# A change to a kernel

A Trainium2 kernel in Tile for eight cores. Each change is traced through the code before it is run; then its result is given, and at the end why.

## The inputs

From the reference program:

~~~python
D_MODEL = 1024
BATCH = 1
SEQ = 512
DEPTH = 2
GRID_W = 64
CTX_LEN = 256
Q_BLOCK = 128
ROPE_BASE = 10000.0
LN_EPS = 1e-6
MLA_HEADS = 6
MLA_NOPE = 64
MLA_ROPE = 32
MLA_V = 64
MLA_Q_RANK = 256
MLA_KV_RANK = 128
DIFF_HEADS = 4
DIFF_DIM = 48
DIFF_V = 2 * DIFF_DIM
HY_CH = 256
HY_ORDER = 2
HY_BANDS = 16
HY_EMB = 1 + 2 * HY_BANDS
HY_FILTER_HIDDEN = 64
HY_TARGET = 1e-2
HY_FAST_DECAY_PCT = 0.3
HY_SLOW_DECAY_PCT = 1.5
HY_MIN_RATE = -math.log(HY_TARGET) / HY_SLOW_DECAY_PCT
HY_MAX_RATE = -math.log(HY_TARGET) / HY_FAST_DECAY_PCT
D_FF = 4 * D_MODEL
N_MOD = 6
D_MIX = MLA_HEADS * MLA_V + DIFF_HEADS * DIFF_V + HY_CH
IN_MLA = MLA_Q_RANK + MLA_KV_RANK + MLA_ROPE
IN_DIFF = 2 * DIFF_HEADS * 2 * DIFF_DIM + DIFF_HEADS * DIFF_V
IN_HY = (HY_ORDER + 1) * HY_CH
D_IN = IN_MLA + IN_DIFF + IN_HY
kernel_name = 'hybrid_mla_diffattn_hyena_dit'
F32 = jnp.float32
~~~

The reference program's inputs, by name, type and shape, before any split over the cores:

~~~text
x: bfloat16 [1, 512, 1024]
c: bfloat16 [1, 1024]
ctx: bfloat16 [1, 256, 1024]
c_ctx: bfloat16 [1024]
w_mod: bfloat16 [2, 1024, 6144]
b_mod: bfloat16 [2, 6144]
w_in: bfloat16 [2, 1024, 2336]
mla_q_norm: bfloat16 [2, 256]
w_q_up: bfloat16 [2, 256, 576]
mla_kv_norm: bfloat16 [2, 128]
w_kv_up: bfloat16 [2, 128, 768]
diff_lambda: bfloat16 [2, 4, 48]
diff_subln: bfloat16 [2, 96]
hy_conv_w: bfloat16 [2, 3, 768]
hy_conv_b: bfloat16 [2, 768]
hy_fw1: bfloat16 [2, 33, 64]
hy_fb1: bfloat16 [2, 64]
hy_fw2: bfloat16 [2, 64, 64]
hy_fb2: bfloat16 [2, 64]
hy_fw3: bfloat16 [2, 64, 1024]
hy_fb3: bfloat16 [2, 1024]
hy_bias: bfloat16 [2, 2, 256]
w_out: bfloat16 [2, 1024, 1024]
b_out: bfloat16 [2, 1024]
ln1_g: bfloat16 [2, 1024]
ln1_b: bfloat16 [2, 1024]
w_ff1: bfloat16 [2, 1024, 4096]
b_ff1: bfloat16 [2, 4096]
w_ff2: bfloat16 [2, 4096, 1024]
b_ff2: bfloat16 [2, 1024]
ln2_g: bfloat16 [2, 1024]
ln2_b: bfloat16 [2, 1024]
~~~

## The kernel

This version passes the check below. Parts that the changes do not touch are left out, as marked.

~~~python
import math
import ml_dtypes
import numpy as np
import concourse.bass as bass
from concourse import mybir
BF = mybir.dt.bfloat16
F32 = mybir.dt.float32
AF = mybir.ActivationFunctionType
AL = mybir.AluOpType
AX = mybir.AxisListType
G8 = [list(range(8))]
ALPHA = 4.0 ** 0.25
EPS = 1e-6
# ... lines 14 to 31 left out
def _tables():
    T = {}
# ... lines 34 to 65 left out
    for base in (0, 64):
        for d in range(48):
            half, i, second = d // 24, (d % 24) % 12, (d % 24) >= 12
            ang = pos[half] * inv12[i]
            cs[base + d] = np.cos(ang)
            sn[base + d] = np.sin(ang)
            if second:
                pm[base + d - 12, base + d] = 1.0
            else:
                pm[base + d + 12, base + d] = -1.0
# ... lines 76 to 81 left out
    for r in range(8):
        for tt in range(64):
            for half, p in enumerate((r, tt)):
                ang = p * inv8
                for s2 in range(2):
                    sl = slice(half * 16 + s2 * 8, half * 16 + s2 * 8 + 8)
# ... lines 88 to 95 left out
def kernel(tc, ins, outs):
    nc = tc.nc
    V, S, P, T = nc.vector, nc.scalar, nc.gpsimd, nc.tensor
# ... lines 99 to 103 left out
    ):
# ... lines 105 to 107 left out
        unit = ["A"]
        def psum(shape=(128, 512), dt=F32):
            return pa.tile(list(shape), dt, name=unit[0], tag="A")
# ... lines 111 to 113 left out
        def st(shape, dt=BF, name=None, tag=None):
            _n[0] += 1
            nm = name or ("t%d" % _n[0])
            return sb.tile(list(shape), dt, name=nm, tag=tag or nm)
        def mm(out, lhsT, rhs, start, stop):
            lastmm[0] = T.matmul(out, lhsT=lhsT, rhs=rhs, start=start, stop=stop)
# ... lines 120 to 137 left out
        XS, CS = slice(0, 64), slice(64, 96)
        SL = (XS, CS)
        TN = (64, 32)
# ... lines 141 to 178 left out
        P.memset(wsl[:, :, 48:64], 0.0)
# ... lines 180 to 204 left out
        fw3b = st([128, 4, 32], name="fw3b")
        win = st([128, 6, 2, 32], F32, name="win")
        f3v = ins["hy_fw3"][:].rearrange("l k (o c) -> (l k) o c", o=4)
        fb3b = st([1, 2, 4, 32], name="fb3b")
# ... lines 209 to 214 left out
        X = K()
        def load_first():
            load_sl_d(0)
            load_mla_up(0)
            dma(out=fw3b[:], in_=f3v[:, :, bass.ds(pid * 32, 32)])
            dma(out=fb3b[:], in_=ins["hy_fb3"][:].rearrange("l (o c) -> l o c", o=4)[:, :, bass.ds(pid * 32, 32)].unsqueeze(0))
# ... lines 221 to 228 left out
        def load_dftu():
            X.dftxu = st([128, 2, 4, 512], name="dftxu", tag="w_ff2")
            for a in range(2):
                dma(out=X.dftxu[:, a], in_=tabs["dftx"][:, 2 + a])
        def load_dft():
            X.dftx = st([128, 2, 4, 512], name="dftx")
            for a in range(2):
                dma(out=X.dftx[:, a], in_=tabs["dftx"][:, a])
            X.dftc = st([128, 4, 2, 256], name="dftc")
            dma(out=X.dftc[:], in_=tabs["dftc"][:])
        def load_mod():
            X.lamr = st([128, 2, 4, 48], name="lamr")
            dma(out=X.lamr[:], in_=ins["diff_lambda"][:].partition_broadcast(128))
            X.prow = st([96, 128], name="prow")
            for i, nm in enumerate(["b_out", "ln1_g", "ln1_b", "ln2_g", "ln2_b", "b_ff2"]):
                dma(out=X.prow[16 * i:16 * i + 16, :], in_=ins[nm][:].rearrange("l (k p) -> (l k) p", p=128))
            X.wmB0 = load_wm(0, 2048, 512, "wmB0")
        def load_mod1():
            X.wmA1 = load_wm(1, 0, 256, "wmA")
            X.wmB1 = load_wm(1, 2048, 512, "wmB1")
        def load_out(l):
            w = W[l]
            w.om = st([128, 3, 1024], name="w_om")
            w.od = st([96, 4, 1024], name="w_od")
            w.oh = st([128, 2, 1024], name="w_oh")
            dma(out=w.om[:], in_=ins["w_out"][l][0:384].rearrange("(k p) f -> p k f", p=128))
            for r in range(8):
                dma(out=w.oh[16 * r:16 * r + 16], in_=ins["w_out"][l][768 + 32 * r:800 + 32 * r].rearrange("(j c) f -> c j f", c=16))
            dma(out=w.od[:], in_=ins["w_out"][l][384:768].rearrange("(k p) f -> p k f", p=96))
        def load_ff1(l):
            w = W[l]
            w.ff1 = st([128, 8, 512], name="w_ff1")
            for a in range(2):
                dma(out=w.ff1[:, :, 256 * a:256 * a + 256], in_=ins["w_ff1"][l].rearrange("(k p) f -> p k f", p=128)[:, :, 256 * a:256 * a + 256])
        def load_ff2(l):
            w = W[l]
            w.ff2 = st([128, 4, 1024], name="w_ff2")
            for a in range(2):
                dma(out=w.ff2[:, :, 512 * a:512 * a + 512], in_=ins["w_ff2"][l].rearrange("(k p) f -> p k f", p=128)[:, :, 512 * a:512 * a + 512])
        avg = st([128, 128], name="avg")
        V.memset(avg[:], 1.0 / 1024)
        ones = st([128, 128], name="ones")
# ... lines 271 to 278 stand in the diff
        V.memset(on256[:], 1.0 / 256)
        avg96 = st([96, 96], name="avg96")
        V.memset(avg96[:], 1.0 / 96)
        def transpose_to(dst, src, n_in):
            ps = psumb()
            cols = src.shape[1]
            T.transpose(ps[0:cols, 0:n_in], src, ident[0:n_in, 0:n_in])
            V.tensor_copy(out=dst, in_=ps[0:cols, 0:n_in])
        def gather(every, mine):
            with tc.collective(replica_groups=G8, shared_outs=[every], sems=1) as cc:
                inc = cc.remote_dma_broadcast_einops(every, mine, remote_sem=cc.sems[0], repeat="R p f -> S p R f")
                cc.wait_inc(cc.sems[0], inc, acquire=[every])
        def gather_tokens(own, j):
            t = st([128, 8, 8 * TN[j]], tag=("hallx", "hallc")[j])
            with tc.collective(replica_groups=G8, shared_outs=[t[:]], sems=1) as cc:
                inc = cc.remote_dma_broadcast_einops(t[:].rearrange("p k (r t) -> p k r t", r=8), own[:, :, SL[j]], remote_sem=cc.sems[0], repeat="R p k t -> S p k R t")
                cc.wait_inc(cc.sems[0], inc, acquire=[t[:]])
            return t
        sT = st([128, 2, 8], name="sT")
        ps = psumb()
        T.transpose(ps[:, 0:16], crow[:], ident[0:16, 0:16])
        ce = st([128, 16], F32, name="ce")
        S.activation(out=ce[:], in_=ps[:, 0:16], func=AF.Exp, scale=-1.0)
        V.tensor_scalar_add(ce[:], ce[:], 1.0)
        V.reciprocal(out=ce[:], in_=ce[:])
        V.tensor_tensor(out=sT[:].rearrange("p a b -> p (a b)"), in0=ps[:, 0:16], in1=ce[:], op=AL.mult)
# ... lines 305 to 318 left out
        MOD = [st([128, 48, 2], F32, name="MOD%d" % l) for l in range(2)]
        def modfin(l, every, off, lo, n):
            V.tensor_tensor(
                out=MOD[l][:, lo:lo + n, :].rearrange("p (r m) c -> p r m c", r=8),
                in0=every[:, :, off:off + n // 4].rearrange("p r (m c) -> p r m c", c=2),
                in1=bc(bm[:, 48 * l + lo:48 * l + lo + n].rearrange("p (r m) -> p r m", r=8).unsqueeze(3), [128, 8, n // 8, 2]), op=AL.add)
        def f32t(nm, j):
            return st([128, 8, TN[j]], F32, tag="%s%d" % (nm, j))
        def ln_norm(j, y, yb, in_psum=False, split=False):
            N = TN[j]
            yield
            ps = psum()
            for k in range(8):
                mm(ps[:, 0:2 * N], avg[:], yb[:, k].rearrange("p a t -> p (a t)"), k == 0, k == 7)
            msq = st([128, N], F32, tag="ln_msq%d" % j)
            S.activation(out=msq[:], in_=ps[:, 0:N], func=AF.Square)
            var = st([128, N], F32, tag="ln_var%d" % j)
            V.tensor_tensor(out=var[:], in0=ps[:, N:2 * N], in1=msq[:], op=AL.subtract)
            last = V.tensor_scalar(out=var[:], in0=var[:], scalar1=0.0, scalar2=EPS, op0=AL.max, op1=AL.add)
            S.activation(out=var[:], in_=var[:], func=AF.Ln)
            rs = st([128, N], F32, tag="ln_rs%d" % j)
            lnexp[0] = S.activation(out=rs[:], in_=var[:], func=AF.Exp, scale=-0.5)
            mu = ps[:, 0:N]
            if in_psum:
                mu = st([128, N], F32, tag="ln_mu%d" % j)[:]
                S.activation(out=mu, in_=ps[:, 0:N], func=AF.Copy)
# ... lines 345 to 347 left out
            with tc.issue_after(last.ins):
                if in_psum:
                    for a in range(2):
                        V.tensor_tensor(out=d[:, 4 * a:4 * a + 4], in0=y[a], in1=bc(mu.unsqueeze(1), [128, 4, N]), op=AL.subtract)
                else:
                    V.tensor_tensor(out=d[:], in0=y, in1=bc(mu.unsqueeze(1), [128, 8, N]), op=AL.subtract)
            if split:
                yield
            lnlast[0] = V.tensor_tensor(out=d[:], in0=d[:], in1=bc(rs[:].unsqueeze(1), [128, 8, N]), op=AL.mult)
            return d
        lnexp, lnlast = [None], [None]
        def affine(out, n, sc, bi, half=None, onact=(1, 5, 7)):
            for k in range(8) if half is None else range(4 * half, 4 * half + 4):
                if k in onact:
                    alast[0] = S.activation(out=out[:, k], in_=n[:, k], func=AF.Identity, scale=sc(k), bias=bi(k))
                else:
                    vlast[0] = V.tensor_scalar(out=out[:, k], in0=n[:, k], scalar1=sc(k), scalar2=bi(k), op0=AL.mult, op1=AL.add)
        alast, vlast = [None], [None]
        def stat_rows(j, y, yb, a):
            sl = slice(4 * a, 4 * a + 4)
            S.activation(out=yb[:, sl, 1, :], in_=y, func=AF.Square)
# ... lines 369 to 382 left out
        def run(gens, order, keep=()):
            for nm in order.split():
                if nm in gens:
                    unit[0] = nm + "_"
                    try:
                        next(gens[nm])
                    except StopIteration:
                        del gens[nm]
            for nm in list(gens):
                if nm not in keep:
                    unit[0] = nm + "_"
                    drain(gens.pop(nm))
# ... lines 395 to 397 left out
        for j in range(2):
            ps = psumb()
            N = TN[j]
            for k in range(8):
                T.transpose(ps[:, N * k:N * k + N], xtok[SL[j], 128 * k:128 * k + 128], ident[SL[j], SL[j]])
            pvs.append(ps[:, 0:8 * N].rearrange("p (k t) -> p k t", k=8))
            S.activation(out=yb[j][:, :, 1, :], in_=pvs[j], func=AF.Square)
# ... lines 405 to 442 left out
        P.tensor_copy(out=ident32[:], in_=ident[:])
# ... lines 444 to 447 left out
        P.memset(fw2[:], 0.0)
        for l in range(2):
            P.tensor_copy(out=fw2[64 * l:64 * l + 64, 64 * l:64 * l + 64], in_=fw2b[64 * l:64 * l + 64, :])
        SF = K()
        FS = ((0, 512), (512, 256))
        def sin_feats():
            S.preload_act_table_set("trig_and_small")
            for stg in range(2):
                u = st([128, 768], F32, tag="ckt32")
                nn = st([128, 768], F32, tag="f_nn")
                h = st([128, 768], F32, name="f_h%d" % stg, tag=("f_h1" if stg else "ckt32"))
                for lo, n in FS:
                    sl = slice(lo, lo + n)
                    ps = psum()
                    if stg == 0:
                        mm(ps[:, 0:n], fw1b[:].rearrange("p a b -> p (a b)"), emb[:, sl], True, True)
                    else:
                        mm(ps[:, 0:n], fw2[:], SF.h[:, sl], True, True)
                    S.activation(out=u[:, sl], in_=ps[:, 0:n], func=AF.Identity, scale=I2P, bias=fsc[:, stg:stg + 1])
                    V.tensor_scalar(out=nn[:, sl], in0=u[:, sl], scalar1=MAGIC, scalar2=MAGIC, op0=AL.add, op1=AL.subtract)
                    V.tensor_tensor(out=nn[:, sl], in0=nn[:, sl], in1=u[:, sl], op=AL.subtract)
                if stg == 0:
                    transpose_to(hcol[:], hrow[:], 10)
                    transpose_to(qcol[:], qrow[:], 14)
                yield
                for lo, n in FS:
                    S.activation(out=h[:, lo:lo + n], in_=nn[:, lo:lo + n], func=AF.Sin, scale=-6.283185)
# ... lines 475 to 481 stand in the diff
            w.q2n = st([128, 2, 6, 64], name="w_q2n")
            w.q2r = st([128, 2, 6, 32], name="w_q2r")
            for kk in range(2):
                qv = w.qup[:, kk].rearrange("p (h d) -> p h d", d=96)
                V.tensor_scalar_mul(w.q2n[:, kk], qv[:, :, 0:64], qcol[:, 2 * l + kk:2 * l + kk + 1])
                V.tensor_scalar_mul(w.q2r[:, kk], qv[:, :, 64:96], qcol[:, 2 * l + kk:2 * l + kk + 1])
            w.kv2 = st([128, 768], name="w_kv2")
            V.tensor_scalar_mul(w.kv2[:], w.kvup[:], qcol[:, 4 + l:5 + l])
            w.uk = st([128, 3, 128], name="w_uk")
            kv = w.kv2[:].rearrange("p (h d) -> p h d", d=128)
            uk_in = st([128, 6, 64], name="uk_in")
            V.tensor_copy(out=uk_in[:], in_=kv[:, :, 0:64])
            if l:
                V.memset(qrf[32:33, :], 0.0)
                V.memset(qaug[64:65, :], 0.0)
            yield
            ps = psumb()
            for j in range(3):
                T.transpose(ps[:, 128 * j:128 * j + 128], uk_in[:, 2 * j:2 * j + 2, :].rearrange("p a b -> p (a b)"), ident[:])
            V.tensor_copy(out=w.uk[:].rearrange("p a b -> p (a b)"), in_=ps[:, 0:384])
        def prep_hy(l):
            w = W[l]
            li = 0.8 - 0.6 * math.exp(-0.3 * l)
            w.sub = st([96, 1], F32, name="w_sub%d" % l)
            V.tensor_scalar_mul(w.sub[:], hcol[:, 6 + l:7 + l], 1.0 - li)
        def prep_gates(l):
            w = W[l]
            M = MOD[l]
            w.b1 = qcol[:, 6 + 4 * l:10 + 4 * l]
            w.gb = []
            for gi, bi in ((2, 0), (5, 5)):
                g = M[:, 8 * gi:8 * gi + 8, :]
# ... lines 514 to 533 stand in the diff
            ab = st([128, nt, 2, 2, 32], BF, tag="f_ab")
            S.activation(out=ab[:], in_=kw[:], func=AF.Abs)
            sm = st([128, nt, 2, 32], BF, tag="f_s")
            V.tensor_tensor(out=sm[:], in0=kw[:, :, :, 0, :], in1=kw[:, :, :, 1, :], op=AL.add)
            df = st([128, nt, 2, 32], BF, tag="f_d")
            V.tensor_tensor(out=df[:], in0=kw[:, :, :, 0, :], in1=kw[:, :, :, 1, :], op=AL.subtract)
            ps = psum()
            for i in range(nt):
                for d in range(2):
                    mm(ps[:, 0:64], ones[:], ab[:, i, :, d, :], i == 0 and d == 0, i == nt - 1 and d == 1)
            mm(ps[:, 64:128], (on512 if inv == 512 else on256)[:], hbb[:, l].rearrange("p a b -> p (a b)"), True, True)
            rn = st([128, 128], F32, tag="f_rn")
            V.tensor_copy(out=rn[:, 64:128], in_=ps[:, 64:128])
            V.tensor_scalar_mul(rn[:, 0:64], ps[:, 0:64], float(inv))
            V.reciprocal(out=rn[:, 0:64], in_=rn[:, 0:64])
            yield
            dft = dft() if callable(dft) else dft
            KR = st([128, nt, 2, 32], F32, name="KR" + nm)
            KS = st([128, nt, 2, 32], F32, name="KS" + nm)
            for mat, src, dst in ((0, sm, KR), (1, df, KS)):
                ps = psum()
                for f in range(nt):
                    for i in range(nt):
                        mm(ps[:, 64 * f:64 * f + 64], dft[:, mat, i, 128 * f:128 * f + 128], src[:, i].rearrange("p a b -> p (a b)"), i == 0, i == nt - 1)
                V.tensor_tensor(out=dst[:].rearrange("p f o c -> p f (o c)"), in0=ps[:, 0:64 * nt].rearrange("p (f c) -> p f c", c=64),
                                in1=bc(rn[:, 0:64].unsqueeze(1), [128, nt, 64]), op=AL.mult)
            V.tensor_tensor(out=KR[:].rearrange("p f o c -> p f (o c)"), in0=KR[:].rearrange("p f o c -> p f (o c)"),
                            in1=bc(rn[:, 64:128].unsqueeze(1), [128, nt, 64]), op=AL.add)
# ... lines 562 to 564 left out
        P.memset(kaug[:], 0.0)
        P.memset(kaug[64:65, :], 1.0)
        qaug = st([128, 768], name="qaug")
        P.memset(qaug[:], 0.0)
        krx = st([128, 768], name="krx")
        P.memset(krx[:], 0.0)
        qrf = st([128, 576], name="qrf")
        P.memset(qrf[:], 0.0)
        P.memset(krx[32:33, :], 1.0)
        KF = {}
        def residual(l, gi, j, x):
            xb = f32t("xb", j)
            V.scalar_tensor_tensor(out=xb[:], in0=x[:], scalar=ALPHA, in1=bc(W[l].gb[gi][1][:, :, j:j + 1], [128, 8, TN[j]]), op0=AL.mult, op1=AL.add)
            return xb
        def mod_rest():
            modB0 = modpart([X.wmB0], "modB0")
            yield
            modfin(0, modB0, 0, 16, 32)
            transpose_to(pcol[:].rearrange("p a b c -> p (a b c)"), X.prow[:], 96)
            lp = st([128, 2, 2, 48], F32, name="lp")
            V.tensor_tensor(out=lp[:], in0=X.lamr[:, :, 0:4:2, :], in1=X.lamr[:, :, 1:4:2, :], op=AL.mult)
            ls = st([128, 2, 2], F32, name="ls")
            V.reduce_sum(out=ls[:], in_=lp[:], axis=AX.X)
            le = st([128, 2, 2], F32, name="le")
            S.activation(out=le[:], in_=ls[:], func=AF.Exp)
            for ll in range(2):
                li = 0.8 - 0.6 * math.exp(-0.3 * ll)
                V.tensor_scalar(out=nlam[:, ll:ll + 1], in0=le[:, ll, 1:2], scalar1=le[:, ll, 0:1], scalar2=li, op0=AL.subtract, op1=AL.subtract)
# ... lines 593 to 598 left out
        def mod_next():
            modB1 = modpart([X.wmA1, X.wmB1], "modB1")
# ... lines 601 to 606 left out
        nlam = st([128, 2], F32, name="nlam")
        R.hown = hown
        def layer(l, gens):
            w = W[l]
            ctxq = l == 0
            NT = 96 if ctxq else 64
            CL = (0, 1) if ctxq else (0,)
            w.io = K()
            def mla_pre(io):
                p1 = psum()
                for k in range(8):
                    mm(p1[0:NT, 0:416], R.hown[:, k, 0:NT], w.mla[:, k, :], k == 0, k == 7)
                ssq = st([96, 2], F32, tag="m_ssq")[0:NT]
                junk = st([96, 256], BF, tag="m_junk")[0:NT]
                S.activation(out=junk[:], in_=p1[0:NT, 0:256], func=AF.Square, accum_out=ssq[:, 0:1])
                S.activation(out=junk[:, 0:128], in_=p1[0:NT, 256:384], func=AF.Square, accum_out=ssq[:, 1:2])
                V.tensor_scalar(out=ssq[:, 0:1], in0=ssq[:, 0:1], scalar1=1.0 / 256, scalar2=EPS, op0=AL.mult, op1=AL.add)
                V.tensor_scalar(out=ssq[:, 1:2], in0=ssq[:, 1:2], scalar1=1.0 / 128, scalar2=EPS, op0=AL.mult, op1=AL.add)
                yield
                S.activation(out=ssq[:], in_=ssq[:], func=AF.Ln)
                S.activation(out=ssq[:], in_=ssq[:], func=AF.Exp, scale=-0.5)
                cn = st([96, 384], BF, tag="m_cn")[0:NT]
                V.tensor_scalar_mul(cn[:, 0:256], p1[0:NT, 0:256], ssq[:, 0:1])
                V.tensor_scalar_mul(cn[:, 256:384], p1[0:NT, 256:384], ssq[:, 1:2])
                yield
                pt = psumb()
                for j in range(3):
                    T.transpose(pt[:, NT * j:NT * j + NT], cn[:, 128 * j:128 * j + 128], ident[0:NT, 0:NT])
                cT3 = st([128, 3, NT], BF, name="cT3_%d" % l, tag="m_cT3")
                S.activation(out=cT3[:].rearrange("p a b -> p (a b)"), in_=pt[:, 0:3 * NT], func=AF.Copy)
                yield
                pr = psum()
                for kk in range(2):
                    mm(pr[0:NT, 0:192], cT3[:, kk, :], w.q2r[:, kk].rearrange("p h d -> p (h d)"), kk == 0, kk == 1)
                qr = st([96, 7, 32], BF, tag="m_qr")[0:NT]
                S.activation(out=qr[:, 0:6].rearrange("p a b -> p (a b)"), in_=pr[0:NT, 0:192], func=AF.Copy)
                S.activation(out=qr[:, 6], in_=p1[0:NT, 384:416], func=AF.Copy)
                r1 = st([96, 7, 32], BF, tag="m_r1")[0:NT]
                V.tensor_tensor(out=r1[:], in0=qr[:], in1=mrope[0:NT, 0], op=AL.mult)
                r2 = st([96, 14, 2, 8], BF, tag="m_r2")[0:NT]
                q4 = qr[:].rearrange("p h (a s d) -> p (h a) s d", a=2, s=2)
                s4 = mrope[0:NT, 1].rearrange("p h (a s d) -> p (h a) s d", a=2, s=2)
                V.tensor_tensor(out=r2[:, :, 0, :], in0=q4[:, :, 1, :], in1=s4[:, :, 0, :], op=AL.mult)
                V.tensor_tensor(out=r2[:, :, 1, :], in0=q4[:, :, 0, :], in1=s4[:, :, 1, :], op=AL.mult)
                V.tensor_tensor(out=r1[:].rearrange("p a b -> p (a b)"), in0=r1[:].rearrange("p a b -> p (a b)"),
                                in1=r2[:].rearrange("p a s d -> p (a s d)"), op=AL.add)
                yield
                pt = psumb()
                for h in range(7):
                    T.transpose(pt[0:32, NT * h:NT * h + NT], r1[:, h, :], ident[0:NT, 0:NT])
                ptv = pt[0:32, 0:6 * NT].rearrange("p (h t) -> p h t", t=NT)
                S.activation(out=qrf[0:32, 0:384].rearrange("p (h t) -> p h t", h=6), in_=ptv[:, :, 0:64], func=AF.Copy)
                if ctxq:
                    S.activation(out=qrf[0:32, 384:576].rearrange("p (h t) -> p h t", h=6), in_=ptv[:, :, 64:96], func=AF.Copy)
                kro = st([32, 96], BF, tag="m_kro")
                S.activation(out=kro[:, 0:NT], in_=pt[0:32, 6 * NT:7 * NT], func=AF.Copy)
# ... lines 663 to 665 left out
                io.ckx = ckx
# ... lines 667 to 675 left out
                for j in range(3):
                    for kk in range(2):
                        mm(pq[:, NT * j:NT * j + NT], w.q2n[:, kk, 2 * j:2 * j + 2, :].rearrange("p h d -> p (h d)"), cT3[:, kk, :], kk == 0, kk == 1)
                qn = st([128, 3, NT], BF, name="qn_%d" % l, tag="m_qn")
                S.activation(out=qn[:].rearrange("p a b -> p (a b)"), in_=pq[:, 0:3 * NT], func=AF.Copy)
                qaf = st([128, 576], BF, tag="m_qaf")
                yield
                for half in range(2):
                    pq = psum()
                    for i in range(3):
                        b0 = 64 * half
                        mm(pq[:, NT * i:NT * i + NT], w.uk[b0:b0 + 64, i, :], qn[b0:b0 + 64, i, :], True, True)
                    pqv = pq[:, 0:3 * NT].rearrange("p (a b) -> p a b", b=NT)
                    S.activation(out=qaf[:, 0:384].rearrange("p (h t) -> p h t", h=6)[:, half:6:2], in_=pqv[:, :, 0:64], func=AF.Copy)
                    if ctxq:
                        S.activation(out=qaf[:, 384:576].rearrange("p (h t) -> p h t", h=6)[:, half:6:2], in_=pqv[:, :, 64:96], func=AF.Copy)
                io.qaf = qaf
                yield
            def mla_ctx(io):
# ... lines 695 to 699 left out
                S.activation(out=junk[0:32, 0:128], in_=p1[0:32, 0:128], func=AF.Square, accum_out=ssq[:])
                V.tensor_scalar(out=ssq[:], in0=ssq[:], scalar1=1.0 / 128, scalar2=EPS, op0=AL.mult, op1=AL.add)
                S.activation(out=ssq[:], in_=ssq[:], func=AF.Ln)
                S.activation(out=ssq[:], in_=ssq[:], func=AF.Exp, scale=-0.5)
# ... lines 704 to 713 left out
                parts = [io.ckx[:, 512:768], krx[0:32, 512:768]]
# ... lines 715 to 723 left out
            def hyena(nt, dft, nm, to, tn, tg):
# ... lines 725 to 730 left out
                S.activation(out=v[:], in_=ps[0:96, 0:n], func=AF.Identity, scale=hcol[:, 3 * l + 1:3 * l + 2], bias=hcol[:, 8 + l:9 + l])
                V.scalar_tensor_tensor(out=v[:, 1:n], in0=ps[0:96, 0:n - 1], scalar=hcol[:, 3 * l:3 * l + 1], in1=v[:, 1:n], op0=AL.mult, op1=AL.add)
                V.scalar_tensor_tensor(out=v[:, 0:n - 1], in0=ps[0:96, 1:n], scalar=hcol[:, 3 * l + 2:3 * l + 3], in1=v[:, 0:n - 1], op0=AL.mult, op1=AL.add)
# ... lines 734 to 741 left out
                S.activation(out=gt[:], in_=pv[:, :, 32:96], func=AF.Copy)
                for o in range(2):
# ... lines 744 to 754 left out
                    V.tensor_tensor(out=pA[:], in0=zf, in1=bc(KR[:, :, o, :].unsqueeze(2), [128, nt, 2, 32]), op=AL.mult)
                    V.tensor_tensor(out=pB[:], in0=zf, in1=bc(KS[:, :, o, :].unsqueeze(2), [128, nt, 2, 32]), op=AL.mult)
                    yf = st([128, 2, nt, 32], BF, tag="h_yf" + tg)
                    V.tensor_tensor(out=yf[:, 0], in0=pA[:, :, 0, :], in1=pB[:, :, 1, :], op=AL.subtract)
                    V.tensor_tensor(out=yf[:, 1], in0=pA[:, :, 1, :], in1=pB[:, :, 0, :], op=AL.add)
# ... lines 760 to 766 left out
                    V.tensor_tensor(out=zn[:], in0=ps[:, 0:32 * nt].rearrange("p (a b) -> p a b", b=32),
                                    in1=gt[:, :, 32 * o:32 + 32 * o], op=AL.mult)
# ... lines 769 to 775 left out
                if len(done) == len(CL):
                    with tc.collective(replica_groups=G8, shared_outs=[yrecv[:]], sems=1) as cc:
                        inc = 0
                        for j in range(2):
                            inc += cc.remote_dma_broadcast_einops(
                                yrecv[:, j, 0:NT], ysend[16 * j:16 * j + 16, :, 0:NT], remote_sem=cc.sems[0], rearrange="R c S t -> S (R c) t")
# ... lines 782 to 786 left out
            orecv = st([96, 8, 96], BF, tag="d_or")
            mx = st([128, 6], BF, tag="d_mx")
            def diff_qk():
                def proj(lo, n, src):
# ... lines 791 to 793 left out
                    S.activation(out=qk[:, lo:lo + n], in_=ps[0:112, 0:n], func=AF.Copy)
                def keys(lo, n):
                    ps = psum()
                    mm(ps[0:48, 0:n], dik[64:112, :], qk[64:112, lo:lo + n], True, True)
                    S.activation(out=kaug[0:48, lo:lo + n], in_=ps[0:48, 0:n], func=AF.Copy)
# ... lines 799 to 803 left out
                V.tensor_tensor(out=t1[:], in0=qk[:, 0:512], in1=dcos[:], op=AL.mult)
                t2 = st([112, 512], BF, tag="d_t2")
                V.tensor_tensor(out=t2[:], in0=ps[0:112, :], in1=dsin[:], op=AL.mult)
                V.tensor_tensor(out=qk[64:112, 0:512], in0=t1[64:112], in1=t2[64:112], op=AL.add)
                V.tensor_tensor(out=qaug[0:48, 0:512], in0=t1[0:48], in1=t2[0:48], op=AL.add)
# ... lines 809 to 816 left out
            def diff_v():
                for i0, i1, src in ((0, 2, 0), (2, 4, 0), (4, 6, 1)):
# ... lines 819 to 823 left out
                    S.activation(out=vt[:, i0:i1].rearrange("p a b -> p (a b)"), in_=ps[:, 0:192], func=AF.Copy)
                    yield
            def diff_att():
                nq = 6 if ctxq else 4
                mx2 = st([128, 2, 4], BF, tag="d_mx2")
                for i in range(4):
                    ps = psum()
                    mm(ps[:], qaug[:, 128 * i:128 * i + 128], kaug[:, 0:512], True, True)
                    V.reduce_max(out=mx2[:, 0, i:i + 1], in_=ps[:], axis=AX.X)
                    yield
                for i in range(0, nq, 2):
# ... lines 835 to 837 left out
                    V.reduce_max(out=(mx2[:, 1, i:i + 2] if i < 4 else mx[:, 4:6]), in_=ps[:].rearrange("p (a b) -> p a b", a=2), axis=AX.X)
# ... lines 839 to 841 left out
                for lo, n in ((0, 4), (4, nq - 4)):
# ... lines 843 to 847 left out
                    S.activation(out=qaug[64:65, 128 * lo:128 * (lo + n)], in_=ps[64:65, 0:128 * n], func=AF.Copy, scale=-1.0)
# ... lines 849 to 851 left out
                for i in range(6):
# ... lines 853 to 855 left out
                    S.activation(out=pT[:, i, 0:512], in_=ps[:, 0:512], func=AF.Exp, scale=dsc)
                    yield
                    if i >= 4 and ctxq:
                        ps = psum()
                        mm(ps[:, 0:256], kt, qaug[:, 512:768], True, True)
                        S.activation(out=pT[:, i, 512:768], in_=ps[:, 0:256], func=AF.Exp, scale=dsc)
# ... lines 862 to 865 left out
                for lo, n, kts, to, tn in segs:
                    pz = psum()
                    for a, i in enumerate(kts):
                        mm(pz[0:96, 0:n], ones[:, 0:96], pT[:, i, lo:lo + n], a == 0, a == len(kts) - 1)
                    rz = st([96, 512], F32, tag="d_rz")
                    S.activation(out=rz[:, 0:n], in_=pz[0:96, 0:n], func=AF.Ln)
                    S.activation(out=rz[:, 0:n], in_=rz[:, 0:n], func=AF.Exp, scale=-1.0)
# ... lines 873 to 876 left out
                    V.tensor_tensor(out=osend[:, :, to:to + tn], in0=po[0:96, 0:n].rearrange("p (s t) -> p s t", s=8),
                                    in1=rz[:, 0:n].rearrange("p (s t) -> p s t", s=8), op=AL.mult)
                    yield
                with tc.collective(replica_groups=G8, shared_outs=[orecv[:]], sems=1) as cc:
                    inc = cc.remote_dma_broadcast_einops(orecv[:, :, 0:NT], osend[:, :, 0:NT], remote_sem=cc.sems[0], rearrange="R p S f -> S p R f")
                    cc.wait_inc(cc.sems[0], inc, acquire=[orecv[:]])
                yield
            def mla_att(io):
                qaf, ckx = io.qaf, io.ckx
# ... lines 886 to 897 left out
                for a in range(3):
                    ps = psum()
                    scores(ps[:], 128 * a, 128, 0, 512)
                    V.reduce_max(out=mxn[:, 0, a:a + 1], in_=ps[:], axis=AX.X)
# ... lines 902 to 905 left out
                V.reduce_max(out=mxn[:, 1, 0:2], in_=ps[:].rearrange("p (a b) -> p a b", a=2), axis=AX.X)
# ... lines 907 to 911 left out
                V.reduce_max(out=mxn[:, 1, 2:3], in_=ps[:, 0:256], axis=AX.X)
                V.tensor_max(mxm[:, 0:3], mxn[:, 0], mxn[:, 1])
                yield
                if ctxq:
                    V.reduce_max(out=mxm[:, 3:4], in_=ps[:, 256:512], axis=AX.X)
                    ps = psum()
                    scores(ps[0:64, 0:256], 512, 64, 512, 256)
                    V.reduce_max(out=mxm[0:64, 4:5], in_=ps[0:64, 0:256], axis=AX.X)
                    yield
                for g0, tiles in ((0, qts[0:3]), (384, qts[3:])):
# ... lines 922 to 928 left out
                    S.activation(out=qrf[32:33, g0:g0 + gn], in_=ps[32:33, 0:gn], func=AF.Copy, scale=-1.0)
# ... lines 930 to 932 left out
                for i in range(6):
                    for lo, n in ((0, 384), (384, 192)):
# ... lines 935 to 939 left out
                        S.activation(out=pTm[:, i, lo:lo + n], in_=ps[:, 0:n], func=AF.Exp, scale=msc)
                        yield
                on = st([128, 6, 96], BF, tag="m_on")
                segs = [(0, 384, list(range(6)), 0, 64)]
                if ctxq:
                    segs.append((384, 192, [4, 5], 64, 32))
                for lo, n, kts, to, tn in segs:
                    pz = psum()
                    for a, i in enumerate(kts):
                        mm(pz[:, 0:n], ones[:], pTm[:, i, lo:lo + n], a == 0, a == len(kts) - 1)
                    rz = st([128, 384], F32, tag="m_rz")
                    S.activation(out=rz[:, 0:n], in_=pz[:, 0:n], func=AF.Ln)
                    S.activation(out=rz[:, 0:n], in_=rz[:, 0:n], func=AF.Exp, scale=-1.0)
                    yield
                    po = psum()
                    for a, i in enumerate(kts):
                        mm(po[:, 0:n], ckt[:, i, :], pTm[:, i, lo:lo + n], a == 0, a == len(kts) - 1)
                    V.tensor_tensor(out=on[:, :, to:to + tn], in0=po[:, 0:n].rearrange("p (h t) -> p h t", h=6),
                                    in1=rz[:, 0:n].rearrange("p (h t) -> p h t", h=6), op=AL.mult)
                    yield
                ps = psum()
                for h in range(6):
                    b0 = 64 * (h % 2)
                    mm(ps[b0:b0 + 64, 96 * (h // 2):96 * (h // 2) + NT], w.kv2[:, 128 * h + 64:128 * h + 128], on[:, h, 0:NT], True, True)
                om = st([128, 3, 96], BF, tag="o_m")
# ... lines 965 to 972 stand in the diff
                gens["Fc"] = filters(0, 2, 4, lambda: X.dftc[:, 2:4], 256, "c0")
                gens["F"] = filters(1, 4, 0, X.dftxu, 512, "x1")
                gens["G"] = mod_rest()
# ... lines 976 to 1004 stand in the diff
                    yield
                x = f32t(("xr_b", "xr_a")[gi], j)
                yb = st([128, 8, 2, TN[j]], tag="yb%d" % j)
                for a in range(2):
                    affine(x, n, lambda k: pcol[:, 1 + 2 * gi, l, k:k + 1], lambda k: pcol[:, 2 + 2 * gi, l, k:k + 1], half=a)
                    stat_rows(j, x[:, 4 * a:4 * a + 4, :], yb, a)
                return x, yb
            h2 = st([128, 8, 96], tag="h2")
            hall2 = {}
            xbs = {}
            def out_proj(j):
                N, tl = TN[j], SL[j]
                xb = R.xb0[j]
                g = w.gb[0][0]
                y = f32t("y", j)
                yb = st([128, 8, 2, N], tag="yb%d" % j)
                pws = [psum(), psum()]
                for a in range(2):
                    mm(pws[a][:, 0:4 * N], zer[:], ident[:, 0:1].to_broadcast([128, 4 * N]), True, False)
                    for i in range(5):
                        wt, rx, q = ((w.oh, yrecv, i), (w.om, om, i - 2))[i > 1]
                        for m4 in range(4):
                            m = 4 * a + m4
                            mm(pws[a][:, N * m4:N * m4 + N], wt[:, q, 128 * m:128 * m + 128], rx[:, q, tl], False, False)
                yield
                for a in range(2):
                    for m4 in range(4):
                        k = 4 * a + m4
                        for i in range(4):
                            mm(pws[a][:, N * m4:N * m4 + N], w.od[:, i, 128 * k:128 * k + 128], od[:, i, tl], False, m4 == 3 and i == 3)
                    for m4 in range(4):
                        k = 4 * a + m4
                        V.scalar_tensor_tensor(out=y[:, k], in0=pws[a][:, N * m4:N * m4 + N], scalar=g[:, k, j:j + 1], in1=xb[:, k], op0=AL.mult, op1=AL.add)
                    stat_rows(j, y[:, 4 * a:4 * a + 4, :], yb, a)
                    if j and a == 0:
                        yield
                x1, yb = yield from post_norm(j, y[:], yb, 0)
                n2 = yield from ln_norm(j, x1[:], yb)
                modulate(l, j, n2, h2, 1)
                hall2[j] = gather_tokens(h2, j)
# ... lines 1045 to 1060 stand in the diff
                R.hown = st([128, 8, 96], tag="hown")
            ffp = {}
            def ffn_up(j):
                lo, n = fsegs[j]
                for m in range(4):
                    ps = psum()
                    for k in range(8):
                        mm(ps[:, 0:n], w.ff1[:, k, 128 * m:128 * m + 128], hall2[j][:, k, :], k == 0, k == 7)
                    rl = st([128, 512], BF, tag=("d_t1", "d_t2")[m % 2])
                    S.activation(out=rl[:, 0:n], in_=ps[:, 0:n], func=AF.Relu, bias=w.b1[:, m:m + 1])
                    V.tensor_tensor(out=hid[:, m, lo:lo + n], in0=rl[:, 0:n], in1=rl[:, 0:n], op=AL.mult)
                    yield
            def ffn_down(j):
                lo, n = fsegs[j]
                N = TN[j]
                g = w.gb[1][0]
                prt2 = st([128, 2, 8, 4, N], BF, tag=("wmB1", "dftc")[j])
                rcv = st([128, 2, 8, 4 * N], BF, tag=("wmB0", "hallc")[j])
                ffp[j] = rcv
                for hf in range(2):
                    prt = prt2[:, hf]
                    for m4 in range(4):
                        m = 4 * hf + m4
                        ps = psum()
                        for kk in range(4):
                            mm(ps[:, 0:n], w.ff2[:, kk, 128 * m:128 * m + 128], hid[:, kk, lo:lo + n], kk == 0, kk == 3)
# ... lines 1087 to 1089 left out
                        else:
                            S.activation(out=prt[:, :, m4, :], in_=src, func=AF.Identity, scale=g[:, m, j:j + 1])
# ... lines 1092 to 1099 left out
            def ffn_end(j):
                N = TN[j]
                yb = st([128, 8, 2, N], tag="yb%d" % j)
                pf = [psum() for _ in range(2)]
                yv = [p_[:, 0:4 * N].rearrange("p (k t) -> p k t", k=4) for p_ in pf]
                for hf in range(2):
                    mm(pf[hf][:, 0:4 * N], ident32[:], xbs[j][:, 4 * hf:4 * hf + 4, :].rearrange("p k t -> p (k t)"), True, False)
                yield
                for hf in range(2):
                    for r in range(8):
                        mm(pf[hf][:, 0:4 * N], ident[:], ffp[j][:, hf, r, :], False, r == 7)
# ... lines 1111 to 1142 left out
            for j in CL:
                gens["U%d" % j] = ffn_up(j)
                gens["W%d" % j] = ffn_down(j)
                gens["E%d" % j] = ffn_end(j)
            if l == 0:
                gens["P"] = prep_mla(1)
                gens["L"] = loads(lambda: (load_mla_in(1), load_mla_up(1)), lambda: (load_sl_h(1), load_sl_d(1)), lambda: load_out(1))
                run(gens, "X1 Y U0 U0 X1 U0 U0 X0 X1 L W0 W0 W0 W0 N L W0 W0 W0 W0 E0 U1 B U1 U1 U1 E0 E0 W1 W1 W1 W1 P W1 W1 P L W1 W1 E0 E0 E1", keep=("E0", "E1"))
            else:
                run(gens, "Y U0 U0 X0 U0 U0 U0 W0 W0 W0 W0 W0 W0 W0 W0 W0 E0")
            return gens
        layer(1, layer(0, {}))
        pe_order.__exit__(None, None, None)
~~~

## The check

Each version is built for the chip and then run in the instruction-level simulator with its race detector on. The run must end, and the outputs must be finite and agree with the reference within bounds. A version can fail by a data race, a semaphore race, a deadlock, NaN or inf, wrong values, a read of memory that it has not written, or a refusal by the build. The simulator fills memory that was never written with NaN and refuses most reads of bytes that still belong to an earlier tile. Tile gives a tile its slot at its first write; tiles of one tag take their slots in the order in which the code first writes them, while other ready work may be reordered; a deadlock over slots is found when the kernel is built.

## Change 1, to the kernel above

~~~diff
--- before.py
+++ after.py
@@ -271,8 +271,6 @@
         V.memset(ones[:], 1.0)
         zer = st([128, 128], name="zer")
         V.memset(zer[:], 0.0)
-        onef = st([1, 128], F32, name="onef")
-        V.memset(onef[:], 1.0)
         on512 = st([1, 128], name="on512")
         V.memset(on512[:], 1.0 / 512)
         on256 = st([1, 128], name="on256")
@@ -475,7 +473,10 @@
                 SF.h = h
                 if stg == 0:
                     yield
+            SF.hb = st([128, 2, 768], name="f_hb")
+            S.activation(out=SF.hb[:, 0], in_=SF.h[:], func=AF.Copy)
             S.preload_act_table_set("natural_log_exp_and_others")
+            V.tensor_tensor(out=SF.hb[:, 1], in0=SF.h[:], in1=SF.hb[:, 0], op=AL.subtract)
         pcol = st([128, 6, 2, 8], F32, name="pcol")
         def prep_mla(l):
             w = W[l]
@@ -514,20 +515,18 @@
                 gbias = st([128, 8, 2], F32, name="gbias%d_%d" % (l, gi))
                 V.tensor_tensor(out=gbias[:], in0=g, in1=bc(pcol[:, bi, l, :].unsqueeze(2), [128, 8, 2]), op=AL.mult)
                 w.gb.append((g, gbias))
-        fw3 = st([128, 128], F32, name="fw3")
-        ff3 = st([1, 2, 128], F32, name="ff3")
         def prep_first():
             yield from prep_mla(0)
             yield
-            V.tensor_copy(out=fw3[:], in_=fw3b[:].rearrange("p a b -> p (a b)"))
-            V.tensor_copy(out=ff3[:].rearrange("p a b -> p (a b)"), in_=fb3b[:].rearrange("p a b c -> p (a b c)"))
             prep_hy(0)
         def filters(l, nt, base, dft, inv, nm):
             kw = st([128, nt, 2, 2, 32], F32, tag="f_nn")
             for i in range(nt):
                 ps = psum()
-                mm(ps[:, 0:128], SF.h[64 * l:64 * l + 64, 128 * (base + i):128 * (base + i) + 128], fw3[64 * l:64 * l + 64, :], True, False)
-                mm(ps[:, 0:128], onef[:], ff3[:, l, :], False, True)
+                rw = slice(64 * l, 64 * l + 64)
+                for a in range(2):
+                    mm(ps[:, 0:128], SF.hb[rw, a, 128 * (base + i):128 * (base + i) + 128], fw3b[rw].rearrange("p a b -> p (a b)"), a == 0, False)
+                mm(ps[:, 0:128], ones[0:1, :], fb3b[:, l].rearrange("p a b -> p (a b)"), False, True)
                 V.tensor_tensor(out=kw[:, i], in0=ps[:, 0:128].rearrange("p (o d c) -> p o d c", o=2, d=2),
                                 in1=bc(win[:, base + i].unsqueeze(1), [128, 2, 2, 32]), op=AL.mult)
             yield
@@ -965,8 +964,23 @@
                 V.tensor_copy(out=om[:, :, 0:NT], in_=ps[:, 0:288].rearrange("p (a b) -> p a b", b=96)[:, :, 0:NT])
                 io.om = om
                 yield
+            od = st([96, 4, 96], BF, tag="o_d")
+            def diff_combine():
+                N, tl = NT, slice(0, NT)
+                dd = st([96, 4, N], F32, tag="o_dd")
+                V.scalar_tensor_tensor(out=dd[:], in0=orecv[:, 1:8:2, tl], scalar=nlam[0:96, l:l + 1], in1=orecv[:, 0:8:2, tl], op0=AL.mult, op1=AL.add)
+                dsq = st([96, 4, N], BF, tag="o_dsq")
+                S.activation(out=dsq[:], in_=dd[:], func=AF.Square)
+                yield
+                ps = psum()
+                mm(ps[0:96, 0:4 * N], avg96[:], dsq[:].rearrange("p a b -> p (a b)"), True, True)
+                rr = st([96, 4 * N], F32, tag="o_rr")
+                V.tensor_scalar_add(rr[:], ps[0:96, 0:4 * N], EPS)
+                S.activation(out=rr[:], in_=rr[:], func=AF.Ln)
+                S.activation(out=rr[:], in_=rr[:], func=AF.Exp, scale=-0.5)
+                V.scalar_tensor_tensor(out=od[:, :, tl], in0=dd[:], scalar=w.sub[:, 0:1], in1=rr[:].rearrange("p (a b) -> p a b", a=4), op0=AL.mult, op1=AL.mult)
             gens.update({"M": mla_pre(w.io), "Hx": hyena(4, lambda: X.dftx, "x%d" % l, 0, 64, "x"), "Q": diff_qk(), "V": diff_v(),
-                         "D": diff_att(), "A": mla_att(w.io)})
+                         "D": diff_att(), "A": mla_att(w.io), "C": diff_combine()})
             if ctxq:
                 gens["Hc"] = hyena(2, lambda: X.dftc, "c0", 64, 32, "c")
                 gens["Fx"] = filters(0, 4, 0, X.dftxu, 512, "x0")
@@ -976,29 +990,14 @@
                 gens["L"] = loads(load_dft, load_mod, lambda: load_out(0), lambda: load_ff1(0), lambda: load_ff2(0), load_mod1)
                 gens["P"] = prep_first()
                 gens["S"] = sin_feats()
-                run(gens, "S M S Hx S Q S Hc L V V M V P M Q P P M Fx M Q Hx M Fx Q Hc M Fx Fc Hx M Q Fc Hx L Fc Q M Fc Hx Hc D A D A Hx Hc D A D A Hx Hc D A L "
-                    "D A Hc D G A D Hc D A F D A F D F G D F D F D F D L A D A D A D D D D D L A A A A A L A A A A A")
+                run(gens, "S M S Hx S Q Hc S L V V V Fx M P M Q P M P Hx Hc M Q Fx M Q M L Fx Q Fc D D Hx Fc D D Hx Fc Hc A A Hx D Hc A D Hx Hc A L D A Hx Hc A D A D Hc A A Hc "
+                    "G D D D F D A D F D A D F D D D D A D A L D A D D A A C A A G A L A A C L A A A A")
             else:
                 gens["Mc"] = mla_ctx(w.io)
                 gens["Y"] = once(lambda: warm(5, R.hown[:, :, 0:64]))
                 gens["L"] = loads(lambda: load_ff1(1), lambda: load_ff2(1))
-                run(gens, "E1 E1 M M Y M E1 M E1 Hx M E1 Q V V Q Mc M Hx Q Hx D Mc M D Hx D D Hx Q V Q M Hx D D E0 D D D L A D A D A D A D A D A D A A D A D D D A")
+                run(gens, "E1 E1 M M Y M E1 M E1 Hx M E1 Q V V Q Mc M Hx Q Hx D Mc M D Hx D D Hx Q V Q M Hx D D E0 A A D A D L A D A D A D A D D A D L A D D A A A C A A C A A")
             om = w.io.om
-            od = st([96, 4, 96], BF, tag="o_d")
-            def diff_combine():
-                N, tl = NT, slice(0, NT)
-                dd = st([96, 4, N], F32, tag="o_dd")
-                V.scalar_tensor_tensor(out=dd[:], in0=orecv[:, 1:8:2, tl], scalar=nlam[0:96, l:l + 1], in1=orecv[:, 0:8:2, tl], op0=AL.mult, op1=AL.add)
-                dsq = st([96, 4, N], BF, tag="o_dsq")
-                S.activation(out=dsq[:], in_=dd[:], func=AF.Square)
-                yield
-                ps = psum()
-                mm(ps[0:96, 0:4 * N], avg96[:], dsq[:].rearrange("p a b -> p (a b)"), True, True)
-                rr = st([96, 4 * N], F32, tag="o_rr")
-                V.tensor_scalar_add(rr[:], ps[0:96, 0:4 * N], EPS)
-                S.activation(out=rr[:], in_=rr[:], func=AF.Ln)
-                S.activation(out=rr[:], in_=rr[:], func=AF.Exp, scale=-0.5)
-                V.scalar_tensor_tensor(out=od[:, :, tl], in0=dd[:], scalar=w.sub[:, 0:1], in1=rr[:].rearrange("p (a b) -> p a b", a=4), op0=AL.mult, op1=AL.mult)
             def post_norm(j, y, yb, gi):
                 n = yield from ln_norm(j, y, yb, gi == 1)
                 if gi == 1 and j == 1:
@@ -1045,16 +1044,15 @@
                 yield
                 xbs[j] = residual(l, 1, j, x1)
                 yield
-            gens = {"C": diff_combine()}
-            gens.update({"X%d" % j: out_proj(j) for j in CL})
+            gens = {"X%d" % j: out_proj(j) for j in CL}
             if l == 0:
                 gens["N"] = mod_next()
                 gens["B"] = once(lambda: prep_hy(1))
                 gens["Y"] = once(lambda: warm(12, h2[:, :, 0:64]))
-                run(gens, "C X0 X1 C X0 X1 X0 N X1 X0", keep=("X0", "X1", "N", "B", "Y"))
+                run(gens, "X0 X1 X0 X1 X0 N X1 X0", keep=("X0", "X1", "N", "B", "Y"))
             else:
                 gens["Y"] = once(lambda: warm(14, h2[:, :, 0:64]))
-                run(gens, "C X0 C X0 X0 X0", keep=("X0", "Y"))
+                run(gens, "X0 X0 X0 X0", keep=("X0", "Y"))
             hid = st([128, 4, 768], BF, tag="hid")
             fsegs = [(0, 512), (512, 256)]
             if l == 0:
~~~

### Trace

1. The hunks in order.
 - Tile `onef` ([1,128] F32) and its memset go.
 - `sin_feats` gains `SF.hb`, [128,2,768] bf16: a ScalarE copy, then a VectorE subtract.
 - `fw3`, `ff3` and their copies go. `filters` does three bf16 matmuls per tile, using `fw3b`, `fb3b` and `ones`.
 - `diff_combine` and `od` move up, before the attention `run`, and enter `gens` as "C". Both attention order strings are rewritten.
 - After the attention run, `gens` no longer holds "C" and the two order strings lose their C tokens.

2. Removed names. The printed uses of `onef`, `fw3` and `ff3` all stand in removed lines. Whether a left-out line uses one cannot be seen. Per-partition space: 512 + 512 + 1024 = 2048 bytes leave and 2*768*2 = 3072 arrive, so growth is 1024 bytes. The total cannot be formed.

3. Does the split keep the precision of the F32 product? `SF.hb[:, 0]` is h rounded to bf16, and `SF.hb[:, 1]` is the remainder `in0=SF.h[:], in1=SF.hb[:, 0], op=AL.subtract`, rounded again. The sum carries about 16 bits of h. `fw3` and `ff3` were F32 copies of the bf16 tiles `fw3b` and `fb3b`, so those operands lose nothing. The subtract reads two SBUF inputs, both from partition 0, and computes in FP32 as the Trainium skill's VectorE page states. The two writes land in different halves of one tile, with the second dependent on the first. Values hold.

4. Shapes of the new matmuls. For l = 0, `rw` is 0:64; for l = 1, it is 64:128. lhsT is [64,128], and rhs `fw3b[rw]` flattens [64,4,32] to [64,128]. Both start on the same partition. The bias term is `ones[0:1, :]` [1,128] by `fb3b[:, l]` flattened to [1,128]. Flags: a = 0 gives start True, a = 1 gives start False, and the bias gives start False, stop True. That is one group over columns 0:128 of a PSUM tile, in F32, so `first_mm` falls only on the first matmul. `ones` is set to 1.0 at its definition. `fw3b` and `fb3b` are filled by DMA in `load_first`. Legal operands, written before use provided `load_first` runs, and its call is left out.

5. Does `SF.hb` exist when `filters` first runs? `sin_feats` yields in the middle of stage 0, at the end of stage 0 and in the middle of stage 1, so the fourth `next` does the last Sin and `hb`. The new string opens "S M S Hx S Q Hc S L V V V Fx": the fourth S precedes the first Fx. Closed by that order. The Copy precedes `S.preload_act_table_set("natural_log_exp_and_others")`; the Trainium skill's ScalarE page lists copy as a filler in every set.

6. Tag `f_nn` is shared by both `nn` tiles and by `kw`. In the string all three Fx tokens come before the first Fc, and all three Fc before the first F. `kw` is last read in the second step of its own generator (`df`). So each `kw` is finished with, in code order, before the next one's first write. No slot cycle here.

7. P and `w.sub`. `prep_first` runs `prep_mla(0)` with one printed yield, then its own yield, then `prep_hy(0)`: three steps. The string gives "P M Q P M P", so `w.sub` is written long before C. `hcol` comes from stage 0 of S. This input of `diff_combine` is safe.

8. The other inputs of `diff_combine`. Its first step, up to its `yield`, holds
 `V.scalar_tensor_tensor(out=dd[:], in0=orecv[:, 1:8:2, tl], scalar=nlam[0:96, l:l + 1], ...)`.
 So the first C reads `orecv` and `nlam`. Who writes `nlam`? The printed writer is in `mod_rest`:
 `V.tensor_scalar(out=nlam[:, ll:ll + 1], in0=le[:, ll, 1:2], ...)`.
 That generator does `modB0 = modpart([X.wmB0], "modB0")`, then `yield`, then `modfin`, the transpose into `pcol`, `lp`, `ls`, `le` and the loop that writes `nlam`. The write therefore belongs to the second G step, not the first.

9. Does a second G precede the first C? The first half of the layer 0 string, from "S M S" to "A D A D Hc A A Hc", holds no G. The second half is "G D D D F D A D F D A D F D D D D A D A L D A D D A A C A A G A L A A C L A A A A". Counting: G once at its start, then C, then A A, then the second G. At the first C only step one of `mod_rest` has been issued. `run` makes one `next(gens[nm])` per token and drains leftovers only after the whole string, so nothing advances G in between.

10. Was the old order different? The old string had both G tokens inside the attention run, and C ran only in the later `run`, after `mod_rest` had been drained. The move has taken away that ordering.

11. Could `nlam` hold anything earlier? It is created by `nlam = st([128, 2], F32, name="nlam")`, and the following printed lines, `R.hown = hown` and `def layer`, do not fill it. It has its own tag, so no earlier tile supplies bytes under that name. No other printed line writes it. A left-out memset would at most turn the failure into a wrong lambda, since the real value still comes later.

12. Could the scheduler repair this? Dependencies follow the order in which instructions are traced: the read comes first, and the write in G is then a write after a read. It cannot become the read's producer. Tile gives the slot at the first write, so the read at C names a tile without written bytes. In layer 1 `nlam` has been written already, so that part is sound.

13. Remaining places. `X.wmB0` is set by the second L, before the first G. `X.dftc` is set by the first L, before Fc's third step. `od` and `om` are read by `out_proj` after the run has drained everything. How many steps D takes cannot be counted, because yields are left out, so whether `orecv` is full at C is not settled here. It is not needed.

14. Weighing. The filter change looks sound. The certain fault is layer 0's first C reading `nlam` before the second G has issued its only printed write, and it holds on every schedule because it is fixed in code order. Forecast: the version is stopped on a read of memory that was never written.

Verdict before the run: it reads memory that it has not written, or goes out of bounds (chance of passing: 4 in 100).

### Result

The version read memory that it had not written, or went out of bounds.

~~~text
concourse.bass_interp.WorkerFailure: Worker process crashed during simulation: 1 (exit code 1), 2 (exit code 1), 4 (exit code 1), 5 (exit code 1), 6 (exit code 1), 8 (exit code 1)
Worker 1 raised RuntimeError: Attempt to read data for sbuf tensor nlam_343 (id: 71) accessed memory that's uninitialized
(The other workers' errors are in this exception's `raised`, and on stderr.)
~~~

## Trying a fix

Step 9 of the trace found this: worker 1's uninitialized `nlam_343` is the `nlam` of layer 0's first `C`. The second `G` must be issued before that `C`. Exchanging those two tokens supplies this and keeps `C` inside the attention run; layer 1 needs no change.

~~~diff
--- before.py
+++ after.py
@@ -992,5 +992,5 @@
                 gens["S"] = sin_feats()
                 run(gens, "S M S Hx S Q Hc S L V V V Fx M P M Q P M P Hx Hc M Q Fx M Q M L Fx Q Fc D D Hx Fc D D Hx Fc Hc A A Hx D Hc A D Hx Hc A L D A Hx Hc A D A D Hc A A Hc "
-                    "G D D D F D A D F D A D F D D D D A D A L D A D D A A C A A G A L A A C L A A A A")
+                    "G D D D F D A D F D A D F D D D D A D A L D A D D A A G A A C A L A A C L A A A A")
             else:
                 gens["Mc"] = mla_ctx(w.io)
~~~

The second `G` writes `nlam` and now precedes the first `C` by two `A` tokens, so the read has a producer in code order. Its inputs come from the second `L` and the first `G`. No tile or token count changes. The remaining risk is `orecv`: left-out yields hide whether the 24 `D` tokens of layer 0 and the 16 of layer 1 reach its collective before `C`. The rewritten strings were probably counted for it, so passing is likely. Chance of passing: 82 in 100.

The patched version passed the check.

The run confirms that `nlam` is written before both layers' C reads it, and it bears out the try's count for `orecv`, which was a guess over left-out yields; the patched version was not run on a chip. The patch cures the fault with an order the data needs. It gives up a little early placement: layer 0's first C now comes three tokens later. The early C and the bf16 filter matmuls stay, though no run tested either alone.

## Why change 1 failed

The deciding rule is that a dependency follows the order in which the code issues the instructions: a read issued before the write cannot wait for it. The refusal of a never-written read comes from the check and the message; the order of the two steps comes from the code.

In the kernel before the change, C ran in a later `run`, after `mod_rest` had been drained.

A chip would be harmed too: by the code, layer 0 would scale by whatever bytes `nlam` held, giving a wrong difference of attention outputs. Not run on a chip.

The trace in hindsight. The forecast was right, by the true cause. Steps 8, 9 and 12 hold and decided it. The recount agrees with them, and also on four S tokens before the first Fx, three Fx before the first Fc, three Fc before the first F, and growth of 3072 - 2048 = 1024 bytes.

Step 11 allowed for a left-out memset of `nlam`; the message settles that none came before the read. Step 4 rested on the left-out call of `load_first`, step 2 on left-out uses of removed names, and step 13 left open whether `orecv` was full at C. The patched version settles these for the check, since it keeps the filter change and the early C. The trace named no second fault, and the patched version's run showed none.

To carry over. When a generator moves from a later `run` into an earlier interleaved order string, list the tiles that each of its steps reads and count tokens to confirm that the step writing each tile, after any `yield`, comes before the step that reads it.
